# A change to a kernel

A Trainium2 kernel in raw Bass. Each change is traced through the code before it is run; then its result is given, and at the end why.

## The inputs

From the reference program:

~~~python
D_MODEL = 1024
BATCH = 1
SEQ = 512
DEPTH = 1
HEAD_DIM = 64
N_HEADS_NSA = 8
N_KV_NSA = 2
GROUP_NSA = N_HEADS_NSA // N_KV_NSA
N_HEADS_FOX = 8
MIX_WIDTH = (N_HEADS_NSA + N_HEADS_FOX) * HEAD_DIM
NSA_Q_W = N_HEADS_NSA * HEAD_DIM
NSA_KV_W = N_KV_NSA * HEAD_DIM
FOX_W = N_HEADS_FOX * HEAD_DIM
PROJ_SIZES = (NSA_Q_W, NSA_KV_W, NSA_KV_W, NSA_KV_W, NSA_KV_W, NSA_KV_W, NSA_KV_W,
              3 * N_HEADS_NSA, FOX_W, FOX_W, FOX_W, N_HEADS_FOX)
IN_WIDTH = sum(PROJ_SIZES)
D_FF = 2816
D_PLE = 256
ROPE_THETA = 500000.0
ROT_DIM = HEAD_DIM // 4
CMP_BLOCK = 32
CMP_STRIDE = 16
CMP_HIDDEN = 256
SEL_BLOCK = 64
SEL_TOPK = 16
WINDOW = 512
NSA_Q_BLOCK = 32
FOX_Q_BLOCK = 128
FORCED_SCORE = 1e6
EPS = 1e-6
NEG = -1e30
N_META = 16
HGRN_HEADS = 8
HGRN_EXPAND = 128
HGRN_FDIM = HGRN_HEADS * HGRN_EXPAND
HGRN_VDIM = D_MODEL
HGRN_HEAD_V = HGRN_VDIM // HGRN_HEADS
CONV_DIM = D_MODEL
CONV_WIDTH = 3
FFN_CONV_WIDTH = 3
CHUNK = 64
IN_TOTAL = sum(IN_SIZES)
def setup_inputs(seed=0):
    out = dict(first_inputs(seed))
    for name, value in second_inputs(seed + 1).items():
        if name != "x":
            out[name + "_2"] = value
    return out
def setup_inputs(seed=0):
    import zlib
    import numpy as np
    out = dict(_drawn_inputs(seed))
    spreads = {}
    factors = {'q_norm_nsa': 2.757,
     'k_norm_cmp': 3.819,
     'k_norm_slc': 5.796,
     'k_norm_win': 6.628,
     'cmp_pos_k': 8.0,
     'cmp_pos_v': 3.469,
     'ffn2_norm': 3.491,
     'ple_gate_norm': 6.872,
     'ple_norm': 2.844,
     'lb_param_2': 8.0,
     'attn_norm_w_2': 4.246,
     'hgrn_norm_w_2': 61.747,
     'ffn_norm_w_2': 26.692,
     'ffn_conv_b_2': 40.075,
     'final_norm_w_2': 7.79}
    for name, (base, spread) in spreads.items():
        noise = np.random.default_rng([zlib.crc32(name.encode()), seed]).standard_normal(out[name].shape)
        drawn = base * np.exp(spread * noise) if base else spread * noise
        out[name] = jnp.asarray(drawn.astype(out[name].dtype))
    for name, factor in factors.items():
        out[name] = (out[name] * factor).astype(out[name].dtype)
    return out
~~~

## The kernel

This version passes the check below. Parts that the changes do not touch are left out, as marked.

~~~python
from contextlib import ExitStack
import concourse.bass as bass
from concourse import mybir
F32 = mybir.dt.float32
F32R = mybir.dt.float32r
U8 = mybir.dt.uint8
ACT = mybir.ActivationFunctionType
ALU = mybir.AluOpType
AX_X = mybir.AxisListType.X
P = 128
D = 1024
KD = D // P
S = 512
M = 16
T = M + S
TT = S // P
# ... lines 17 to 19 left out
NH = 8
# ... lines 21 to 26 left out
UNIT = 2048
# ... lines 28 to 32 left out
QA, KC, GA_C, QF, FL_C = 0, 512, 1280, 1304, 2840
U_QA, U_KC, U_VC, U_KS, U_VS, U_KW, U_VW, U_QF, U_KF, U_VF = 0, 4, 5, 6, 7, 8, 9, 10, 14, 18
U_N = 22
# ... lines 36 to 38 left out
W_DN1 = W_UP1 + 22
W_IN1 = W_DN1 + 11
W_OUT1 = W_IN1 + 12
W_UP2 = W_OUT1 + 4
W_DN2 = W_UP2 + 22
W_PLG = W_DN2 + 11
W_PLP = W_PLG + 4
W_IN2 = W_PLP + 1
W_OUT2 = W_IN2 + 36
W_UP3 = W_OUT2 + 4
# ... lines 49 to 54 stand in the diff
     ("out_norm_nsa", 4), ("out_norm_fox", 4), ("attn_norm_w_2", 8), ("ffn_norm_w_2", 8),
     ("ffn_conv_b_2", 22), ("hgrn_norm_w_2", 1)],
# ... lines 57 to 60 left out
NROWS = [sum(n for _, n in r) for r in ROWS]
NROWS[2] += len(HEAD_ROWS)
def column(name, c=0):
    for t, rows in enumerate(ROWS):
        at = 0
# ... lines 66 to 68 left out
            at += k
        if t == 2:
# ... lines 71 to 77 stand in the diff
FOX_STEPS = [(hh, i, 0) for hh in range(4) for i in range(TT)]
STEPS = 2 * len(NSA_STEPS) + 2 * len(FOX_STEPS)
# ... lines 80 to 100 left out
LEVEL_SEQ = level_sequence()
# ... lines 102 to 107 left out
def build(nc, a, out):
    ctx = ExitStack()
    with ctx:
# ... lines 111 to 117 left out
        def at(name, shape, off, dt=F32):
            return nc.alloc_sbuf_tensor_at(name, shape, dt, offset=base + off)
        def sb(name, shape, dt=F32):
            n = 1 if dt == U8 else 4
            for x in shape[1:]:
                n *= x
            return at(name, shape, area(n), dt)
        h = sb("h", [P, KD, T])
        XN = area(2 * KD * T * 4)
        xh = at("xh", [P, KD, T], XN, F32R)
        xl = at("xl", [P, KD, T], XN + KD * T * 4, F32R)
        raw = sb("raw", [P, 2, UNIT])
        whi = sb("whi", [P, 2, UNIT], F32R)
        wlo = sb("wlo", [P, 2, UNIT], F32R)
        TMP = area(4 * T * 4)
        tmp = at("tmp", [P, 4, T], TMP)
        ident = sb("ident", [P, P])
        causal = sb("causal", [P, P])
        headones = sb("headones", [P, P])
        rot = sb("rot", [P, P])
# ... lines 138 to 140 left out
        cmpneg = sb("cmpneg", [P, TT, 32])
        cmprow = sb("cmprow", [P, TT])
        levelmask = sb("levelmask", [P, 8, P], U8)
        cols = sb("cols", [P, 3, P])
# ... lines 145 to 151 stand in the diff
        lbt = sb("lbt", [P, 4, 8])
        ttm = sb("ttm", [P, 2, VH, 8])
        AR = area(2 * FT * S * 4)
# ... lines 155 to 161 left out
        R2 = AR + U_N * S * 4
        w1 = at("w1", [P, 2, 16, CH], R2)
        blk = at("blk", [P, 2, 16, NKV, 32], R2 + 32768)
        vtok = at("vtok", [P, TT, 768], R2)
        otok = at("otok", [P, TT, D], R2 + 12288)
        prob = at("prob", [P, 3, S], R2 + 28672)
        probT = at("probT", [P, 3, TT, P], R2 + 34816)
        hid = at("hid", [P, 2, 2, NKV, 32], R2 + 40960)
        kcmp = at("kcmp", [P, 64], R2 + 41984)
# ... lines 171 to 177 stand in the diff
        qst = at("qst", [P, 2, S], XN + 8192)
        cst = at("cst", [8, 4, S], XN + 12288)
        cum = at("cum", [8, S], XN + 20480)
# ... lines 181 to 186 stand in the diff
        eT = at("eT", [P, KD, S], AR + 16384)
        p_tok = at("p_tok", [P, TT, DP], AR + 32768)
# ... lines 189 to 204 left out
        ps = ctx.enter_context(nc.psum_tensor("ps", [P, 8, 512], F32))
        def sem(name):
            return ctx.enter_context(nc.semaphore(name))
        const_in = sem("const_in"); ident_in = sem("ident_in"); levels_in = sem("levels_in"); rows_in = sem("rows_in"); x_in = sem("x_in")
        raw_in = [sem("raw_in0"), sem("raw_in1")]
        cmp_in = sem("cmp_in"); p_in = sem("p_in"); gain_in = sem("gain_in"); stored = sem("stored")
# ... lines 211 to 217 stand in the diff
        acth_done = sem("acth_done"); actl_done = sem("actl_done")
        conv_in = sem("conv_in"); conv_step = sem("conv_step")
        u_ready = sem("u_ready"); gatep_done = sem("gatep_done")
        usq = sem("usq"); ussq = sem("ussq"); ustd = sem("ustd"); urstd = sem("urstd")
        urb = sem("urb"); unorm = sem("unorm"); urot = sem("urot"); rope_step = sem("rope_step")
# ... lines 223 to 229 stand in the diff
        o_step = sem("o_step"); o_done = sem("o_done")
        osq_done = sem("osq_done"); ostd = sem("ostd"); orstd = sem("orstd"); oscaled = sem("oscaled")
        otr = sem("otr")
        pT_done = sem("pT_done"); pT_cp = sem("pT_cp"); ph_ready = sem("ph_ready"); pl_ready = sem("pl_ready")
        gate_ready = sem("gate_ready"); e_mm = sem("e_mm"); e_ready = sem("e_ready")
        sig_done = sem("sig_done"); p2_step = sem("p2_step"); p2_free = sem("p2_free")
        lev_cp = sem("lev_cp"); hsq = sem("hsq"); hssq = sem("hssq"); hstd = sem("hstd"); hrstd = sem("hrstd")
        hrb = sem("hrb"); h2_step = sem("h2_step")
        vev = sem("vev"); k_ready = sem("k_ready"); az = sem("az")
        lev_mm = sem("lev_mm"); lev_sel = sem("lev_sel"); lev_up = sem("lev_up")
        amx_mm = sem("amx_mm"); amx_cp = sem("amx_cp"); o2_mm = sem("o2_mm"); o2_cp = sem("o2_cp")
        fT = sem("fT"); fsq = sem("fsq"); fstd = sem("fstd"); frstd = sem("frstd"); f_ready = sem("f_ready")
# ... lines 242 to 247 left out
        WHOLE = [(M, S, 0)]
        BOTH = [(0, HB, 0), (HB, HB, 1)]
        CONV = [(M - 4, 258, 0), (M + 254, 258, 1)]
        SSQ, RB = 5, 6
# ... lines 252 to 256 left out
        def _(sp):
            def const(dst, src):
                sp.dma_start(dst, src).then_inc(const_in, 16)
# ... lines 260 to 262 left out
            sp.dma_start(meta_tok[:], a["meta_tokens_2"]).then_inc(x_in, 16)
            sp.dma_start(levels_f[:], a["k_levels"]).then_inc(levels_in, 16)
            for t, rows in enumerate(ROWS):
                r = 0
                for name, n in rows:
                    src = a[name]
                    for _ in range(len(src.shape) - 1):
                        src = src.flatten_outer_dims() if len(src.shape) > 2 else src
                    if len(src.shape) == 2:
                        src = src.rearrange("a b -> (a b)")
                    sp.dma_start(rows_t[r:r + n, t, :], src.rearrange("(a b) -> a b", b=P)).then_inc(rows_in, 16)
                    r += n
            for name in HEAD_ROWS:
                for half in range(2):
                    sp.dma_start(rows_t[r:r + 1, 2, half * HD:(half + 1) * HD], a[name]).then_inc(rows_in, 16)
                r += 1
            const(causal[:], a["k_causal"])
            const(headones[:], a["k_headones"])
            const(rot[:], a["k_rot"])
            const(cosb[:], a["k_cos"])
# ... lines 283 to 289 stand in the diff
                sp.dma_start(w_view(raw, slot, kt), src).then_inc(raw_in[slot], 16)
            def col_unit(name):
# ... lines 292 to 309 left out
            def square(first, name):
                w = col_unit(name)
                s = first % 2
                with sp.Fori(0, 2) as i:
                    for e in range(2):
                        load(first + 2 * i + e, (s + e) % 2, KD, w((2 * i + e) * UC))
            up(W_UP1, "ffn1_wg", "ffn1_wu")
            down(W_DN1, "ffn1_wd")
            w = col_unit("w_in")
            s = W_IN1 % 2
            with sp.Fori(0, 2) as i:
                for e in range(2):
# ... lines 322 to 331 stand in the diff
            sp.wait_ge(h_ready, 2 * KD)
            for n, name in enumerate(("cmp_k_w1", "cmp_v_w1")):
                sp.dma_start(w1[:, n], a[name][0].rearrange("(k p) n -> p k n", p=P)).then_inc(cmp_in, 16)
            for n, name in enumerate(("cmp_k_w2", "cmp_v_w2")):
                sp.dma_start(w2[:, n], a[name][0].rearrange("(k p) n -> p k n", p=P)).then_inc(cmp_in, 16)
            square(W_OUT1, "w_out")
            up(W_UP2, "ffn2_wg", "ffn2_wu")
            down(W_DN2, "ffn2_wd")
            sp.wait_ge(h_ready, 4 * KD)
            sp.dma_start(p_tok[:], a["p"][0, 0].rearrange("(i p) n -> p i n", p=P)).then_inc(p_in, 16)
            square(W_PLG, "ple_w_gate")
            load(W_PLP, W_PLP % 2, 2, a["ple_w_proj"][0].rearrange("(k p) n -> p k n", p=P))
            w = col_unit("w_in_2")
            s = W_IN2 % 2
            for n, (c0, c1) in enumerate(((C_Q, C_F), (C_G, C_GA), (C_C, C_X), (C_B, C_GB))):
                with sp.Fori(0, 4) as i:
                    load(W_IN2 + 8 * n + 2 * i, s, KD, w(c0 + i * UC))
                    load(W_IN2 + 8 * n + 2 * i + 1, 1 - s, KD, w(c1 + i * UC))
            with sp.Fori(0, 2) as i:
                for e in range(2):
                    load(W_IN2 + 32 + 2 * i + e, (s + e) % 2, KD, w(C_V + (2 * i + e) * UC))
            square(W_OUT2, "w_out_2")
# ... lines 354 to 356 left out
            sp.wait_ge(h_ready, 7 * KD)
            sp.dma_start(gainb[:], a["final_norm_w_2"].rearrange("(a n) -> a n", a=1).to_broadcast([P, D])).then_inc(gain_in, 16)
            for i in range(TT):
                sp.wait_ge(f_ready, 2 * (i + 1))
                sp.dma_start(out[0, i * P:(i + 1) * P, :], y_tok[:, i, :]).then_inc(stored, 16)
            sp.wait_ge(stored, 16 * TT)
        @block.gpsimd
        def _(pool):
            nc.gpsimd.memset(ones1[:], 1.0).then_inc(setup, 1)
# ... lines 366 to 369 left out
            def lo(u, slot, n=UNIT):
                pool.wait_ge(hi_ready, u + 1)
                nc.gpsimd.tensor_tensor(wlo[:, slot, 0:n], raw[:, slot, 0:n], whi[:, slot, 0:n].bitcast(F32),
                                        ALU.subtract).then_inc(lo_ready, 1)
            def lo_run(u0, u1):
                s = u0 % 2
                with pool.Fori(0, (u1 - u0) // 2) as i:
                    for e in range(2):
                        lo(u0 + 2 * i + e, (s + e) % 2)
# ... lines 379 to 385 stand in the diff
            def hi(u, slot, landed, used=None, n=UNIT):
                act.wait_ge(raw_in[slot], landed)
                if used is not None:
                    act.wait_ge(tiles_done, used)
                nc.scalar.activation(whi[:, slot, 0:n], raw[:, slot, 0:n], ACT.Copy).then_inc(hi_ready, 1)
# ... lines 391 to 395 left out
            def hi_one(u, n=UNIT):
                if u < W_END:
                    hi(u, u % 2, raw_count(u), used_count(u - 2) if u >= 2 else None, n)
            def squares(m, ready, src, c0):
# ... lines 400 to 408 stand in the diff
            def norm(m, v, w, x_only):
                c0 = M if x_only else 0
                squares(m, lambda n: (h_ready, KD * w + n + 1), lambda n: h[:, n, c0:T], c0)
                for n in range(KD):
                    act.wait_ge(normed, KD * v + n + 1)
                    nc.scalar.activation(xh[:, n, c0:T], tmp[:, n % 4, c0:T], ACT.Copy).then_inc(xh_ready, 1)
            def ffn_up(g, first, conv=False):
                with act.Fori(0, F // UC) as i:
                    t0 = tile0(first) + 4 * i
                    hi_pair(first, i)
                    for j in range(2):
                        act.wait_ge(tiles_done, t0 + j + 1)
                        if conv:
                            nc.scalar.activation(tmp[:, j, M - 4:T].rearrange("p (a b) -> p a b", a=2),
                                                 ps[:, 2 * j:2 * j + 2, 0:258], ACT.Copy).then_inc(conv_in, 1)
                        else:
                            nc.scalar.activation(tmp[:, j, M:T], ps[:, j, :], ACT.Silu).then_inc(gate_done, 1)
# ... lines 426 to 433 left out
            def ffn_down(first):
                with act.Fori(0, 5) as i:
                    hi_pair(first, i)
                hi_one(first + 11)
            def square(first):
                with act.Fori(0, 2) as i:
                    hi_pair(first, i)
            act.wait_ge(setup, 4)
            for t in range(3):
                act.wait_ge(colsT, t + 1)
                nc.scalar.activation(cols[:, t, 0:NROWS[t]], ps[:, t, 0:NROWS[t]], ACT.Copy).then_inc(cols_ready, 1)
            hi_one(0)
            act.wait_ge(tiles_done, 1)
            nc.scalar.activation(h[:, :, 0:M], ps[:, 3, 0:KD * M].rearrange("p (n m) -> p n m", n=KD), ACT.Copy).then_inc(meta_ready, 1)
            for n in range(KD):
                act.wait_ge(xT, n + 1)
                nc.scalar.activation(h[:, n, M:T], ps[:, (n + 4) % 8, :], ACT.Copy).then_inc(h_ready, 1)
# ... lines 451 to 454 left out
            ffn_down(W_DN1)
            norm(1, 1, 1, True)
            t0 = tile0(W_IN1)
            with act.Fori(0, 2) as i:
                hi_pair(W_IN1, i)
# ... lines 460 to 472 stand in the diff
                    act.wait_ge(tiles_done, t0 + 12 + 4 * i + j + 1)
                    nc.scalar.activation(uT[:, bass.ds(U_QF + 4 * i + j, 1), :], ps[:, j:j + 1, :], ACT.Copy).then_inc(u_ready, 1)
            act.wait_ge(u_ready, U_N + 1)
            for n, t in enumerate(NORMED):
                if n >= 4:
                    act.wait_ge(ussq, n - 3)
                nc.scalar.activation(tmp[:, n % 4, 0:S], uT[:, t, :], ACT.Square).then_inc(usq, 1)
            act.wait_ge(ussq, len(NORMED))
            nc.scalar.activation(std[:, 0:112], ps[:, 7, 0:112], ACT.Sqrt, bias=epsc[:, 0:1], scale=1.0 / HD).then_inc(ustd, 1)
            for n, t in enumerate((U_VC, U_KC)):
                if t == U_KC:
                    act.wait_ge(rope_step, 3 * ROPED.index(t) + 3)
                for par in range(2):
                    for g in range(NKV):
# ... lines 487 to 494 stand in the diff
            nc.scalar.activation(flg[:, 0, :], flg[:, 1, :], ACT.Ln, bias=1.0).then_inc(fl_step, 1)
# ... lines 496 to 503 left out
            nc.scalar.activation(kcsq[:], ps[:, 6, 256:320], ACT.Square).then_inc(cmp_sq, 1)
            nc.scalar.activation(vcmp[:], ps[0:32, 6, 320:448].rearrange("p (g d) -> p g d", g=NKV), ACT.Copy).then_inc(cmp_sq, 1)
            act.wait_ge(cmp_mm, 4)
            nc.scalar.activation(kcr[:], ps[:, 6, 448:512], ACT.Sqrt, bias=epsc[:, 0:1], scale=1.0 / HD).then_inc(cmp_sq, 1)
            for n in range(6):
                act.wait_ge(vtr, n + 1)
                nc.scalar.activation(vtok[:, :, n * P:(n + 1) * P], ps[:, 2 + n % 2, :].rearrange("p (i d) -> p i d", i=TT),
                                     ACT.Copy).then_inc(v_ready, 1)
# ... lines 512 to 634 left out
            for n in range(VH):
                act.wait_ge(normed, 6 * KD + n + 1)
                nc.scalar.activation(xh[:, n, :], tmp[:, n % 4, :], ACT.Copy).then_inc(xh_ready, 1)
# ... lines 638 to 641 left out
            for i in range(TT):
                for e in range(2):
# ... lines 644 to 647 left out
                    nc.scalar.activation(tmp[:, 0, 0:S], ps[:, n, :], ACT.Square, accum_out=rstd[:, n:n + 1]).then_inc(fsq, 1)
            act.wait_ge(fsum, 1)
            nc.scalar.activation(std[:, 0:TT], std[:, 8:8 + TT], ACT.Sqrt, bias=epsc[:, 0:1], scale=1.0 / D).then_inc(fstd, 1)
        @block.vector
        def _(dve):
            def split_lo(v, n, c0):
# ... lines 654 to 659 stand in the diff
            def norm(m, v, gain, x_only):
                c0 = M if x_only else 0
                rsqrt(m, 1 if x_only else 0)
                dve.wait_ge(rb_done, m + 1)
                for n in range(KD):
                    if n >= 4:
                        dve.wait_ge(xl_ready, KD * v + n - 3)
                    if x_only:
                        nc.vector.scalar_tensor_tensor(tmp[:, n % 4, M:T], h[:, n, M:T], col(gain, n), ps[:, RB, :],
                                                       ALU.mult, ALU.mult).then_inc(normed, 1)
                    else:
                        nc.vector.scalar_tensor_tensor(halves(tmp[:, n % 4, :]), halves(h[:, n, :]), col(gain, n),
                                                       ps[:, RB:RB + 2, 0:HB], ALU.mult, ALU.mult).then_inc(normed, 1)
# ... lines 673 to 675 left out
            def ffn_up(g, first, conv=False):
                with dve.Fori(0, F // UC) as i:
                    t0 = tile0(first) + 4 * i
                    if conv:
                        for j in range(2):
# ... lines 681 to 686 left out
                            nc.vector.tensor_scalar(y, at_[:, M:T], wc(2), bc, ALU.mult, ALU.add).then_inc(conv_step, 1)
                            dve.wait_ge(conv_step, s0 + 1)
                            nc.vector.scalar_tensor_tensor(y, at_[:, M - 1:T - 1], wc(1), y, ALU.mult, ALU.add).then_inc(conv_step, 1)
                            dve.wait_ge(conv_step, s0 + 2)
                            nc.vector.scalar_tensor_tensor(y, at_[:, M - 2:T - 2], wc(0), y, ALU.mult, ALU.add).then_inc(conv_step, 1)
                    for j in range(2):
                        dve.wait_ge(gate_done, FT * g + 2 * i + j + 1)
                        dve.wait_ge(tiles_done, t0 + 2 + j + 1)
                        nc.vector.tensor_tensor(tmp[:, 2 + j, 0:S], tmp[:, j, M:T], ps[:, 4 + 2 * j if conv else 2 + j, :],
                                                ALU.mult).then_inc(prod_done, 1)
                        dve.wait_ge(acth_done, FT * g + 2 * i + j + 1)
# ... lines 698 to 708 stand in the diff
            t, r = column("lb_param_2")
            l0, l1 = cols[:, t, r:r + 8], cols[:, t, r + 8:r + 16]
# ... lines 711 to 715 left out
            nc.vector.tensor_tensor(lbt[:, 2, :], lbt[:, 0, :], lbt[:, 1, :], ALU.add).then_inc(lb_step, 1)
            dve.wait_ge(lb_step, 3)
            nc.vector.reciprocal(lbt[:, 3, :], lbt[:, 2, :]).then_inc(lb_step, 1)
            dve.wait_ge(lb_step, 4)
# ... lines 720 to 728 stand in the diff
            dve.wait_ge(q_scaled, 2)
            for n, t in enumerate(NORMED):
# ... lines 731 to 735 left out
            for n, t in enumerate(ROPED):
                if t in NORMED:
                    dve.wait_ge(unorm, NORMED.index(t) + 1)
                nc.vector.tensor_tensor(tmp[:, n % 2, 0:S], uT[:, t, :], cosb[:], ALU.mult).then_inc(rope_step, 1)
                dve.wait_ge(urot, n + 1)
# ... lines 741 to 750 stand in the diff
                dve.wait_ge(blk_cp, 4 * (n + 1))
                t, r = column("cmp_pos_v" if kind else "cmp_pos_k")
                pos = cols[:, t, r:r + 16].unsqueeze(2).to_broadcast([P, 16, NC])
                for g in range(NKV):
                    nc.vector.tensor_tensor(blk[:, kind, :, g, 0:NC], blk[:, kind, :, g, 0:NC], pos, ALU.add).then_inc(blk_ready, 1)
            dve.wait_ge(fl_step, 2)
            nc.vector.scalar_tensor_tensor(flg[:, 1, :], flg[:, 2, :], 0.0, flg[:, 0, :], ALU.min, ALU.subtract).then_inc(fl_v, 1)
            dve.wait_ge(fl_v, 3)
            nc.vector.tensor_tensor_scan(cum[:], ones1[0:8, 0:1].to_broadcast([8, S]), flg[:, 1, :], 0.0,
                                         ALU.mult, ALU.add).then_inc(fl_v, 1)
            dve.wait_ge(cmp_sq, 3)
            nc.vector.reciprocal(kcr[:], kcr[:]).then_inc(cmp_step, 1)
            dve.wait_ge(cmp_step, 1)
# ... lines 764 to 770 stand in the diff
            def attention(n0, steps, fox):
                NS = len(steps)
                with dve.Fori(0, 2) as it:
                    s0 = n0 + NS * it
                    t0 = 3 * n0 + 3 * NS * it
                    if fox:
                        for hh in range(4):
                            nc.vector.tensor_scalar(cst[:, hh, :], cum[:], ident[0:8, bass.ds(4 * it + hh, 1)], None,
                                                    ALU.mult).then_inc(c_staged, 1)
                    for s in range(NS + 2):
# ... lines 781 to 786 left out
                        if s >= 2:
# ... lines 788 to 803 left out
                            else:
                                dve.wait_ge(o_done, s0 + q)
                                nc.vector.scalar_tensor_tensor(o, ps[:, 6 + q % 2, 0:HD], rg, o, ALU.mult, ALU.add).then_inc(o_done, 1)
# ... lines 807 to 809 left out
            nc.vector.reciprocal(rstd[:, 0:8], std[:, 0:8]).then_inc(orstd, 1)
            dve.wait_ge(orstd, 1)
            for n in range(2 * TT):
                o = otok[:, n // 2, n % 2 * S:(n % 2 + 1) * S]
# ... lines 814 to 838 stand in the diff
            def tile_of(buf, i, j):
                return buf[:, bass.ds(2 * i + j, 1), :].rearrange("p a (b c) -> p (a b) c", b=2)
            t2 = [halves(tmp[:, j, :]) for j in range(4)]
            for n in range(4):
                s1 = 4 * (2, 1, 1, 1)[n]
                with dve.Fori(0, 4) as i:
                    t0 = tile0(W_IN2) + 16 * n + 4 * i
                    f0 = P2 + 16 * n + 4 * i
                    if n == 0:
# ... lines 848 to 850 left out
                        for j in range(2):
                            dve.wait_ge(sig_done, 4 * i + j + 3)
                            nc.vector.tensor_scalar(Fg[:, bass.ds(2 * i + j, 1), :], tmp[:, 2 + j:3 + j, :], lb[:, 1, bass.ds(2 * i + j, 1)],
                                                    lb[:, 0, bass.ds(2 * i + j, 1)], ALU.mult, ALU.add).then_inc(p2_free, 1)
# ... lines 855 to 899 left out
            for lv in range(-1, LEVELS):
                while idx < len(LEVEL_SEQ) and LEVEL_SEQ[idx][0] == lv:
                    _, n, bank = LEVEL_SEQ[idx]
# ... lines 903 to 921 left out
                else:
                    src = Tod if lv % 2 else Tev
# ... lines 924 to 943 left out
            nc.vector.reciprocal(rstd[:, 0:40], std[:, 0:40]).then_inc(hrstd, 1)
            for n in range(KD):
# ... lines 946 to 948 left out
                dve.wait_ge(hrb, n + 1)
# ... lines 950 to 953 left out
                nc.vector.tensor_tensor(tmp[:, n % 4, :], tmp[:, n % 4, :], GA[:, n, :], ALU.mult).then_inc(h2_step, 1)
                dve.wait_ge(h2_step, 2 * n + 2)
                nc.vector.tensor_tensor(tmp[:, n % 4, :], tmp[:, n % 4, :], YB[:, n, :], ALU.add).then_inc(normed, 1)
# ... lines 957 to 965 stand in the diff
            dve.wait_ge(fsq, 2 * TT)
            sums = rstd[:, 0:2 * TT].rearrange("p (i e) -> p i e", e=2)
            nc.vector.tensor_tensor(std[:, 8:8 + TT], sums[:, :, 0], sums[:, :, 1], ALU.add).then_inc(fsum, 1)
            dve.wait_ge(fstd, 1)
            nc.vector.reciprocal(rstd[:, 8:8 + TT], std[:, 0:TT]).then_inc(frstd, 1)
# ... lines 971 to 977 left out
        def _(pe):
            mm = nc.tensor.matmul
# ... lines 980 to 989 left out
            X = (xh, xl)
            def pair(u, p, free, ready=None, banks=1, splits=(WHOLE, WHOLE)):
                for half in range(2):
                    pe.wait_ge(lo_ready, u + half + 1)
                    for e in range(2):
                        j = 2 * half + e
# ... lines 996 to 1017 stand in the diff
                    return last
                mm(ps[:, bank, 0:M], colof(0)[0:M].to_broadcast([M, P]), ident[0:M, 0:M], start=True, stop=True)
                for i in range(TT):
                    c = M + i * P
                    while c < M + (i + 1) * P:
                        b = c // HB
                        end = min(M + (i + 1) * P, (b + 1) * HB)
                        at_ = c - M - i * P
                        last = mm(ps[:, bank + b, c - b * HB:end - b * HB], colof(1 + i).to_broadcast([P, P]),
                                  ident[:, at_:at_ + end - c], start=True, stop=True)
                        c = end
                return last
# ... lines 1030 to 1043 left out
            def ffn_down(g, first):
                s = first % 2
                def unit(u, slot, k, start=False, stop=False):
                    pe.wait_ge(lo_ready, u + 1)
                    pe.wait_ge(actl_done, FT * g + k + 2)
                    wh, wl = w_view(whi, slot, 2), w_view(wlo, slot, 2)
                    for n in range(KD):
                        for e in range(2):
                            for q, (w, x) in enumerate(((wh, act_h), (wl, act_h), (wh, act_l))):
                                last = mm(ps[:, (n + 5) % 8, :], w[:, e, n * P:(n + 1) * P],
                                          x[:, bass.ds(k + e, 1), :].rearrange("p a s -> p (a s)"),
                                          start=(start and e == 0 and q == 0), stop=(stop and e == 1 and q == 2))
                        if stop:
                            last.then_inc(tiles_done, 1)
                    if not stop:
                        last.then_inc(tiles_done, 2)
                pe.wait_ge(prod_done, FT * (g + 1))
                unit(first, s, 0, start=True)
                with pe.Fori(0, 4) as i:
                    for e in range(2):
                        unit(first + 1 + 2 * i + e, (s + 1 + e) % 2, 4 * i + 2 + 2 * e)
                unit(first + 9, (s + 9) % 2, 18)
                unit(first + 10, s, 20, stop=True)
            def square(first, v, ready, w, banks=1, splits=(WHOLE, WHOLE)):
                for i in range(2):
                    pair(first + 2 * i, first % 2,
                         (lambda j: pe.wait_ge(ready, w + j + 1)) if i else None, v if i == 0 else None, banks, splits)
            pe.wait_ge(ident_in, 16)
            pe.wait_ge(rows_in, 16 * N_ROWS)
            for t in range(3):
                nc.tensor.transpose(ps[:, t, 0:NROWS[t]], rows_t[0:NROWS[t], t, :], ident[0:NROWS[t], 0:NROWS[t]]).then_inc(colsT, 1)
# ... lines 1075 to 1078 left out
            for n in range(KD):
# ... lines 1080 to 1083 left out
                    pe.wait_ge(meta_ready, 1)
                for i in range(TT):
# ... lines 1086 to 1095 stand in the diff
            pe.wait_ge(lo_ready, W_IN1 + 5)
            for e in range(2):
                pe.wait_ge(u_ready, 4 + e + 1)
# ... lines 1099 to 1111 stand in the diff
                pair(W_IN1 + 6 + 2 * i, s, lambda j: pe.wait_ge(u_ready, 8 + 4 * i + j))
            pe.wait_ge(const_in, 16 * N_CONST)
            two = headones[:, 0:P:HD]
            for n in range(len(NORMED)):
                pe.wait_ge(usq, n + 1)
                for i in range(TT):
                    last = mm(ps[:, 7, 28 * i + 2 * n:28 * i + 2 * n + 2], tmp[:, n % 4, i * P:(i + 1) * P], two, start=True, stop=True)
# ... lines 1119 to 1126 stand in the diff
                    pe.wait_ge(unorm, NORMED.index(t) + 1)
                if n >= 2:
                    pe.wait_ge(rope_step, 3 * n - 4)
                mm(ps[:, 4 + n % 2, :], rot[:], uT[:, t, :], start=True, stop=True).then_inc(urot, 1)
# ... lines 1131 to 1230 left out
            for n in range(KD):
                if n >= 4:
                    pe.wait_ge(normed, 2 * KD + n - 3)
                for i in range(TT):
# ... lines 1235 to 1244 stand in the diff
                for i in range(TT):
                    last = nc.tensor.transpose(ps[:, 4 + e, i * P:(i + 1) * P], p_tok[:, i, e * P:(e + 1) * P], ident[:])
# ... lines 1247 to 1250 left out
            wh, wl = w_view(whi, W_PLP % 2, 2), w_view(wlo, W_PLP % 2, 2)
            for n in range(KD):
                for k in range(2):
                    for q, (w, x) in enumerate(((wh, p_h), (wl, p_h), (wh, p_l))):
# ... lines 1255 to 1262 stand in the diff
                def step(i, ready):
                    pair(W_IN2 + 8 * n + 2 * i, s, lambda j: pe.wait_ge(p2_free, P2 + 16 * n + 4 * i - 4 + need[j]), ready, 2, (BOTH, BOTH))
# ... lines 1265 to 1271 left out
            for u in range(4):
# ... lines 1273 to 1277 left out
                for g in range(TT + 1):
                    c0 = 0 if g == 0 else M + (g - 1) * P
# ... lines 1280 to 1312 left out
            for n in range(VH):
# ... lines 1314 to 1330 left out
                mm(ps[:, 4, n * M:(n + 1) * M], V[0:M, 0, f], Am[:, n, :], start=True, stop=True).then_inc(o2_mm, 1)
            for n in range(VH):
                pe.wait_ge(hsq, n + 1)
                for i in range(TT + 1):
                    c0 = 0 if i == 0 else M + (i - 1) * P
                    last = mm(ps[:, 5, n * 5 + i:n * 5 + i + 1], tmp[:, n % 4, c0:c0 + P], ones1[:], start=True, stop=True)
                last.then_inc(hssq, 1)
            pe.wait_ge(hrstd, 1)
# ... lines 1339 to 1348 stand in the diff
                for e in range(2):
                    n = 2 * i + e
                    pe.wait_ge(h_ready, 7 * KD)
                    for c in range(4):
                        last = nc.tensor.transpose(ps[:, n, c * P:(c + 1) * P], h[:, 4 * e + c, M + i * P:M + (i + 1) * P], ident[:])
                    last.then_inc(fT, 1)
_IN = ["x", "p", "ffn1_norm", "ffn1_wg", "ffn1_wu", "ffn1_wd", "mix_norm", "w_in", "b_forget", "q_norm_nsa",
# ... lines 1356 to 1406 left out
~~~

## The check

Each version is built for the chip and then run in the instruction-level simulator with its race detector on. The run must end, and the outputs must be finite and agree with the reference within bounds. A version can fail by a data race, a semaphore race, a deadlock, NaN or inf, wrong values, a read of memory that it has not written, or a refusal by the build. The simulator fills memory that was never written with NaN and refuses most reads of bytes that still belong to an earlier tile.

## Change 1, to the kernel above

~~~diff
--- before.py
+++ after.py
@@ -49,6 +49,7 @@
 W_DN3 = W_UP3 + 22
 W_END = W_DN3 + 11
 GATE_UNIT = W_IN1 + 5
+FL0 = 32
 C_Q, C_F, C_V, C_G, C_B, C_C, C_X, C_GA, C_GB = [D * n for n in range(9)]
 ROWS = [
     [("ffn1_norm", 8), ("mix_norm", 8), ("ffn2_norm", 8), ("ple_gate_norm", 8), ("ple_norm", 8),
@@ -71,7 +72,7 @@
             return t, at + HEAD_ROWS.index(name)
     raise KeyError(name)
 def raw_count(u):
-    return 16 * (u // 2 + 1) + (16 if u >= GATE_UNIT and u % 2 == GATE_UNIT % 2 else 0)
+    return 16 * (u // 2 + 1) + (32 if u >= GATE_UNIT and u % 2 == GATE_UNIT % 2 else 0)
 def used_count(u):
     return 1 + 2 * (u + 1) + 6 * sum(u >= w for w in (W_DN1 + 10, W_DN2 + 10, W_PLP, W_DN3 + 10))
 NSA_STEPS = [(hh, i, b) for hh in range(4) for i in range(TT) for b in (0, 1, 2)]
@@ -145,7 +146,7 @@
         ones1 = sb("ones1", [P, 1])
         epsc = sb("epsc", [P, 1])
         negones = sb("negones", [8, P])
-        forget_b = sb("forget_b", [8, 1])
+        forget_b = sb("forget_b", [FL0 + NH, 1])
         std = sb("std", [P, 112])
         rstd = sb("rstd", [P, 112])
         lb = sb("lb", [P, 2, 8])
@@ -171,7 +172,7 @@
         kcsq = at("kcsq", [P, 64], R2 + 42240)
         kcr = at("kcr", [P, 64], R2 + 42496)
         vcmp = at("vcmp", [32, NKV, HD], R2 + 42752)
-        gsig = at("gsig", [P, TT, 32], R2 + 43264)
+        gsig = at("gsig", [P, TT, 24], R2 + 43264)
         w2 = at("w2", [P, 2, 2, HD], R2 + 43776)
         stat = at("stat", [P, 4, 4], R2 + 44800)
         kD = at("kD", [P, 2, NKV, S], XN)
@@ -181,6 +182,7 @@
         flg = at("flg", [8, 3, S], XN + 22528)
         kst = at("kst", [P, 2, S], XN + 22528)
         osq = at("osq", [P, S], XN + 28672)
+        gateT1 = at("gateT1", [FL0 + NH, S], R2 + 40960)
         kcst = at("kcst", [P, 32], XN + 30720)
         vcst = at("vcst", [32, HD], XN + 30848)
         gateT = at("gateT", [P, KD, S], AR)
@@ -211,7 +213,7 @@
         hi_ready = sem("hi_ready"); lo_ready = sem("lo_ready"); tiles_done = sem("tiles_done")
         setup = sem("setup"); colsT = sem("colsT"); cols_ready = sem("cols_ready")
         xT = sem("xT"); meta_ready = sem("meta_ready"); hid_zero = sem("hid_zero"); gc_ready = sem("gc_ready"); e_step = sem("e_step"); fsum = sem("fsum"); lb_step = sem("lb_step"); lb_exp = sem("lb_exp"); q_scaled = sem("q_scaled")
-        h_ready = sem("h_ready"); sq_ready = sem("sq_ready"); ssq_done = sem("ssq_done")
+        h_ready = sem("h_ready"); sq_ready = sem("sq_ready"); sq_added = sem("sq_added"); ssq_done = sem("ssq_done")
         std_ready = sem("std_ready"); rstd_ready = sem("rstd_ready"); rb_done = sem("rb_done")
         normed = sem("normed"); xh_ready = sem("xh_ready"); xl_ready = sem("xl_ready")
         gate_done = sem("gate_done"); prod_done = sem("prod_done")
@@ -223,7 +225,7 @@
         kdup = sem("kdup"); vtr = sem("vtr"); v_ready = sem("v_ready")
         blk_cp = sem("blk_cp"); blk_ready = sem("blk_ready"); hid_mm = sem("hid_mm")
         hid_ready = sem("hid_ready"); cmp_mm = sem("cmp_mm"); cmp_sq = sem("cmp_sq"); cmp_step = sem("cmp_step")
-        g_ready = sem("g_ready"); fl_mm = sem("fl_mm"); fl_step = sem("fl_step"); fl_v = sem("fl_v")
+        g_ready = sem("g_ready"); gate_mm = sem("gate_mm"); fl_step = sem("fl_step"); fl_v = sem("fl_v")
         q_staged = sem("q_staged"); c_staged = sem("c_staged")
         score_done = sem("score_done"); nmax_done = sem("nmax_done"); exp_done = sem("exp_done")
         trans_done = sem("trans_done"); ptev_done = sem("ptev_done"); pv_done = sem("pv_done")
@@ -283,7 +285,7 @@
             const(sinb[:], a["k_sin"])
             const(cmpneg[:], a["k_cmpneg"])
             const(cmprow[:], a["k_cmprow"])
-            const(forget_b[:], a["b_forget"].rearrange("a n -> n a"))
+            const(forget_b[FL0:FL0 + NH, :], a["b_forget"].rearrange("a n -> n a"))
             def load(u, slot, kt, src, free=True):
                 if free:
                     sp.wait_ge(lo_ready, u - 1)
@@ -322,10 +324,10 @@
                     load(W_IN1 + 2 * i + e, (s + e) % 2, KD, w((2 * i + e) * UC))
             load(W_IN1 + 4, s, KD, w(4 * UC))
             gate_w = a["w_in"][0].rearrange("(k p) n -> p k n", p=P)
-            gslot = raw[:, 1 - s, 0:KD * 32].rearrange("p (k n) -> p k n", k=KD)
+            gslot = raw[:, 1 - s, 0:KD * P].rearrange("p (k n) -> p k n", k=KD)
             sp.wait_ge(lo_ready, GATE_UNIT - 1)
-            sp.dma_start(gslot[:, :, 0:24], gate_w[:, :, GA_C:GA_C + 24]).then_inc(raw_in[1 - s], 16)
-            sp.dma_start(gslot[:, :, 24:32], gate_w[:, :, FL_C:FL_C + 8]).then_inc(raw_in[1 - s], 16)
+            for c0, c1, col0 in ((0, FL0, GA_C), (FL0, FL0 + NH, FL_C), (FL0 + NH, P, 0)):
+                sp.dma_start(gslot[:, :, c0:c1], gate_w[:, :, col0:col0 + c1 - c0]).then_inc(raw_in[1 - s], 16)
             with sp.Fori(0, 3) as i:
                 for e in range(2):
                     load(W_IN1 + 6 + 2 * i + e, (s + e) % 2, KD, w(QF + (2 * i + e) * UC))
@@ -379,7 +381,7 @@
                 if (u1 - u0) % 2:
                     lo(u1 - 1, (u1 - 1) % 2)
             lo_run(0, GATE_UNIT)
-            lo(GATE_UNIT, GATE_UNIT % 2, KD * 32)
+            lo(GATE_UNIT, GATE_UNIT % 2, KD * P)
             lo_run(GATE_UNIT + 1, W_END)
         @block.scalar
         def _(act):
@@ -400,9 +402,9 @@
                 for n in range(KD):
                     act.wait_ge(*ready(n))
                     if n >= 4:
-                        act.wait_ge(ssq_done, KD * m + n - 3)
-                    nc.scalar.activation(tmp[:, n % 4, c0:T], src(n), ACT.Square).then_inc(sq_ready, 1)
-                act.wait_ge(ssq_done, KD * (m + 1))
+                        act.wait_ge(sq_added, (KD - 1) * m + n - 3)
+                    nc.scalar.activation(tmp[:, n % 3 if n else 3, c0:T], src(n), ACT.Square).then_inc(sq_ready, 1)
+                act.wait_ge(ssq_done, m + 1)
                 first = 1 if c0 else 0
                 nc.scalar.activation(std[:, first:5], ps[:, SSQ, first:5], ACT.Sqrt, bias=epsc[:, 0:1],
                                      scale=1.0 / D).then_inc(std_ready, 1)
@@ -460,13 +462,13 @@
                 for j in range(4):
                     act.wait_ge(tiles_done, t0 + 4 * i + j + 1)
                     nc.scalar.activation(uT[:, bass.ds(4 * i + j, 1), :], ps[:, j:j + 1, :], ACT.Copy).then_inc(u_ready, 1)
-            hi_one(GATE_UNIT, KD * 32)
+            hi_one(GATE_UNIT, KD * P)
             hi_one(GATE_UNIT + 1)
             for j in range(2):
                 act.wait_ge(tiles_done, t0 + 8 + j + 1)
                 nc.scalar.activation(uT[:, 8 + j, :], ps[:, j, :], ACT.Copy).then_inc(u_ready, 1)
             act.wait_ge(tiles_done, used_count(GATE_UNIT))
-            nc.scalar.activation(gsig[:, :, :].rearrange("p i n -> p (i n)"), ps[:, 2, 0:TT * 32], ACT.Copy).then_inc(u_ready, 1)
+            nc.scalar.activation(gateT1[:], ps[0:FL0 + NH, 2, :], ACT.Copy).then_inc(u_ready, 1)
             with act.Fori(0, 3) as i:
                 hi_pair(W_IN1, i, 6)
                 for j in range(4):
@@ -487,8 +489,8 @@
                         s0 = uT[g * HD:(g + 1) * HD, t, par:par + 1]
                         win = bass.AP(tensor=s0.tensor, offset=s0.offset, ap=[s0.ap[0], [2, CB // 2], [CS, NC]])
                         nc.scalar.activation(blk[par * HD:(par + 1) * HD, 1 - n, :, g, 0:NC], win, ACT.Copy).then_inc(blk_cp, 1)
-            act.wait_ge(fl_mm, 2)
-            nc.scalar.activation(gsig[:, :, 0:24], gsig[:, :, 0:24], ACT.Sigmoid).then_inc(g_ready, 1)
+            act.wait_ge(gate_mm, 1)
+            nc.scalar.activation(gsig[:], ps[:, 7, 0:TT * 24].rearrange("p (i n) -> p i n", i=TT), ACT.Sigmoid).then_inc(g_ready, 1)
             act.wait_ge(fl_v, 2)
             nc.scalar.activation(flg[:, 1, :], flg[:, 0, :], ACT.Exp).then_inc(fl_step, 1)
             act.wait_ge(fl_step, 1)
@@ -654,6 +656,18 @@
                 dve.wait_ge(xh_ready, KD * v + n + 1)
                 nc.vector.tensor_tensor(xl[:, n, c0:T], tmp[:, n % 4, c0:T], xh[:, n, c0:T].bitcast(F32),
                                         ALU.subtract).then_inc(xl_ready, 1)
+            def add_square(m, n, c0):
+                dve.wait_ge(sq_ready, KD * m + n + 1)
+                if n > 1:
+                    dve.wait_ge(sq_added, (KD - 1) * m + n - 1)
+                nc.vector.tensor_tensor(tmp[:, 3, c0:T], tmp[:, 3, c0:T], tmp[:, n % 3, c0:T], ALU.add).then_inc(sq_added, 1)
+            def updates(m, x_only, update):
+                c0 = M if x_only else 0
+                for n in range(KD):
+                    update(n)
+                    if n > 1:
+                        add_square(m, n - 1, c0)
+                add_square(m, KD - 1, c0)
             def rsqrt(m, first):
                 dve.wait_ge(std_ready, m + 1)
                 nc.vector.reciprocal(rstd[:, first:5], std[:, first:5]).then_inc(rstd_ready, 1)
@@ -698,11 +712,16 @@
                         nc.vector.tensor_tensor(act_l[:, bass.ds(2 * i + j, 1), :], tmp[:, 2 + j:3 + j, 0:S],
                                                 act_h[:, bass.ds(2 * i + j, 1), :].bitcast(F32),
                                                 ALU.subtract).then_inc(actl_done, 1)
-            def ffn_down(first, scale):
-                for n in range(KD):
+            def ffn_down(first, scale, m=None):
+                def add(n):
                     dve.wait_ge(tiles_done, used_count(first + 9) + n + 1)
                     nc.vector.scalar_tensor_tensor(h[:, n, M:T], ps[:, (n + 5) % 8, :], scale, h[:, n, M:T],
                                                    ALU.mult, ALU.add).then_inc(h_ready, 1)
+                if m is None:
+                    for n in range(KD):
+                        add(n)
+                else:
+                    updates(m, True, add)
             dve.wait_ge(cols_ready, 3)
             for n in ("q_norm_nsa", "q_norm_fox"):
                 nc.vector.tensor_scalar(col(n), col(n), HD ** -0.5, None, ALU.mult).then_inc(q_scaled, 1)
@@ -720,9 +739,10 @@
             nc.vector.tensor_tensor(lb[:, 0, :], lbt[:, 0, :], lbt[:, 3, :], ALU.mult).then_inc(lb_step, 1)
             dve.wait_ge(lb_step, 5)
             nc.vector.tensor_scalar(lb[:, 1, :], lb[:, 0, :], -1.0, 1.0, ALU.mult, ALU.add).then_inc(p2_free, P2)
+            updates(0, True, lambda n: None)
             norm(0, 0, "ffn1_norm", True)
             ffn_up(0, W_UP1)
-            ffn_down(W_DN1, 0.5)
+            ffn_down(W_DN1, 0.5, 1)
             norm(1, 1, "mix_norm", True)
             dve.wait_ge(ustd, 1)
             nc.vector.reciprocal(rstd[:, 0:112], std[:, 0:112]).then_inc(urstd, 1)
@@ -741,10 +761,11 @@
                 nc.vector.tensor_tensor(tmp[:, 2 + n % 2, 0:S], ps[:, 4 + n % 2, :], sinb[:], ALU.mult).then_inc(rope_step, 1)
                 dve.wait_ge(rope_step, 3 * n + 2)
                 nc.vector.tensor_tensor(uT[:, t, :], tmp[:, n % 2, 0:S], tmp[:, 2 + n % 2, 0:S], ALU.add).then_inc(rope_step, 1)
+            dve.wait_ge(u_ready, 11)
+            nc.vector.tensor_scalar(flg[:, 2, :], gateT1[FL0:FL0 + NH, :], forget_b[FL0:FL0 + NH, 0:1], None, ALU.add).then_inc(fl_v, 1)
+            dve.wait_ge(gate_mm, 1)
+            dve.wait_ge(fl_v, 1)
             nc.vector.memset(hid[:], 0.0).then_inc(hid_zero, 1)
-            dve.wait_ge(fl_mm, 2)
-            nc.vector.tensor_scalar(flg[:, 2, :], ps[0:8, 7, :], forget_b[:, 0:1], None, ALU.add).then_inc(fl_v, 1)
-            dve.wait_ge(fl_v, 1)
             nc.vector.scalar_tensor_tensor(flg[:, 0, :], flg[:, 2, :], -1.0, flg[:, 2, :], ALU.mult, ALU.min).then_inc(fl_v, 1)
             for n in range(2):
                 kind = 1 - n
@@ -764,7 +785,7 @@
             nc.vector.scalar_tensor_tensor(kcmp[:], ps[:, 6, 256:320], col("k_norm_cmp"), kcr[:], ALU.mult, ALU.mult).then_inc(cmp_step, 1)
             dve.wait_ge(g_ready, 1)
             for i in range(TT):
-                gc = gsig[:, i, 0:24].rearrange("p (n c) -> p n c", c=3)[:, :, 0]
+                gc = gsig[:, i, :].rearrange("p (n c) -> p n c", c=3)[:, :, 0]
                 nc.vector.tensor_scalar(gc, gc, cmprow[:, i:i + 1], None, ALU.mult).then_inc(gc_ready, 1)
             dve.wait_ge(gc_ready, TT)
             dve.wait_ge(fl_v, 4)
@@ -814,25 +835,28 @@
                 nc.vector.tensor_scalar(o, o, rstd[:, n:n + 1], None, ALU.mult).then_inc(oscaled, 1)
             for n in range(KD):
                 split_lo(2, n, M)
-            for n in range(KD):
+            def add_attention(n):
                 dve.wait_ge(tiles_done, tile0(W_OUT1) + n + 1)
                 nc.vector.tensor_tensor(h[:, n, M:T], h[:, n, M:T], ps[:, n % 4, :], ALU.add).then_inc(h_ready, 1)
+            updates(2, True, add_attention)
             norm(2, 3, "ffn2_norm", True)
             ffn_up(1, W_UP2)
-            ffn_down(W_DN2, 0.5)
+            ffn_down(W_DN2, 0.5, 3)
             norm(3, 4, "ple_gate_norm", True)
             for e in range(2):
                 dve.wait_ge(ph_ready, e + 1)
                 nc.vector.tensor_tensor(p_l[:, e, :], ps[:, 4 + e, :], p_h[:, e, :].bitcast(F32), ALU.subtract).then_inc(pl_ready, 1)
+            updates(4, True, lambda n: None)
             rsqrt(4, 1)
             dve.wait_ge(rb_done, 5)
-            for n in range(KD):
+            def add_embedding(n):
                 t = eT[:, n, :]
                 nc.vector.scalar_tensor_tensor(t, t, col("ple_norm", n), ps[:, RB, :], ALU.mult, ALU.mult).then_inc(e_step, 1)
                 dve.wait_ge(e_step, 2 * n + 1)
                 nc.vector.tensor_tensor(t, t, gateT[:, n, :], ALU.mult).then_inc(e_step, 1)
                 dve.wait_ge(e_step, 2 * n + 2)
                 nc.vector.tensor_tensor(h[:, n, M:T], h[:, n, M:T], t, ALU.add).then_inc(h_ready, 1)
+            updates(5, False, add_embedding)
             norm(5, 5, "attn_norm_w_2", False)
             def bank2(j):
                 return ps[:, 2 * j:2 * j + 2, 0:HB]
@@ -957,9 +981,10 @@
                 if n:
                     split_lo(6, n - 1, 0)
             split_lo(6, KD - 1, 0)
-            for n in range(KD):
+            def add_mixed(n):
                 dve.wait_ge(tiles_done, tile0(W_OUT2) + n + 1)
                 nc.vector.tensor_tensor(halves(h[:, n, :]), halves(h[:, n, :]), bank2(n % 4), ALU.add).then_inc(h_ready, 1)
+            updates(6, False, add_mixed)
             norm(6, 7, "ffn_norm_w_2", False)
             ffn_up(2, W_UP3, conv=True)
             ffn_down(W_DN3, 1.0)
@@ -996,22 +1021,16 @@
                         if free is not None:
                             free(j)
                         tile_mm(j, e, (p + half) % 2, X, splits[half], banks, ready if j == 0 else None)
-            def norm_stats(m, w, x_only):
+            def norm_stats(m, x_only):
                 c0s = [0] * (not x_only) + [M + i * P for i in range(TT)]
                 f = 1 if x_only else 0
-                for n in range(KD):
-                    pe.wait_ge(sq_ready, KD * m + n + 1)
-                    if n == 0 and w is not None:
-                        pe.wait_ge(h_ready, KD * w + (7 if w == 5 else 1))
-                    for i, c0 in enumerate(c0s):
-                        last = mm(ps[:, SSQ, f + i:f + i + 1], tmp[:, n % 4, c0:c0 + P], ones1[:],
-                                  start=(n == 0 and i == 0), stop=(n == KD - 1), skip_group_check=True)
-                    last.then_inc(ssq_done, 1)
+                pe.wait_ge(sq_added, (KD - 1) * (m + 1))
+                for i, c0 in enumerate(c0s):
+                    last = mm(ps[:, SSQ, f + i:f + i + 1], tmp[:, 3, c0:c0 + P], ones1[:], start=True, stop=True)
+                last.then_inc(ssq_done, 1)
                 pe.wait_ge(rstd_ready, m + 1)
-                if w is not None:
-                    pe.wait_ge(h_ready, KD * w + KD)
-                spread(rstd, lambda i: rstd[:, i:i + 1], x_only, RB).then_inc(rb_done, 1)
-            def spread(_, colof, x_only, bank):
+                spread(lambda i: rstd[:, i:i + 1], x_only, RB).then_inc(rb_done, 1)
+            def spread(colof, x_only, bank):
                 if x_only:
                     for i in range(TT):
                         last = mm(ps[:, bank, i * P:(i + 1) * P], colof(1 + i).to_broadcast([P, P]), ident[:], start=True, stop=True)
@@ -1086,10 +1105,10 @@
                     last = nc.tensor.transpose(ps[:, b, i * P:(i + 1) * P], x_tok[:, i, n * P:(n + 1) * P], ident[:])
                 last.then_inc(xT, 1)
             pe.wait_ge(setup, 3)
-            norm_stats(0, 0, True)
+            norm_stats(0, True)
             ffn_up(0, 0, W_UP1)
             ffn_down(0, W_DN1)
-            norm_stats(1, 1, True)
+            norm_stats(1, True)
             s = W_IN1 % 2
             pair(W_IN1, s, None, 1)
             pair(W_IN1 + 2, s, lambda j: pe.wait_ge(u_ready, j + 1))
@@ -1099,13 +1118,10 @@
                 tile_mm(e, e, s, X, WHOLE, 1)
             pe.wait_ge(lo_ready, GATE_UNIT + 1)
             pe.wait_ge(u_ready, 7)
-            gh, gl = [w[:, 1 - s, 0:KD * 32].rearrange("p (k n) -> p k n", k=KD) for w in (whi, wlo)]
-            for i in range(TT):
-                c = slice(M + i * P, M + (i + 1) * P)
-                for k in range(KD):
-                    for q, (w, x) in enumerate(((gh, xh), (gl, xh), (gh, xl))):
-                        last = mm(ps[:, 2, i * 32:(i + 1) * 32], x[:, k, c], w[:, k, :],
-                                  start=(k == 0 and q == 0), stop=(k == KD - 1 and q == 2))
+            gh, gl = [w[:, 1 - s, 0:KD * P].rearrange("p (k n) -> p k n", k=KD) for w in (whi, wlo)]
+            for k in range(KD):
+                for q, (w, x) in enumerate(((gh, xh), (gl, xh), (gh, xl))):
+                    last = mm(ps[:, 2, :], w[:, k, :], x[:, k, M:T], start=(k == 0 and q == 0), stop=(k == KD - 1 and q == 2))
             last.then_inc(tiles_done, 2)
             pe.wait_ge(u_ready, 11)
             with pe.Fori(0, 3) as i:
@@ -1119,8 +1135,8 @@
                 last.then_inc(ussq, 1)
             pe.wait_ge(urstd, 1)
             for i in range(TT):
-                last = nc.tensor.transpose(ps[0:8, 7, i * P:(i + 1) * P], gsig[:, i, 24:32], ident[:])
-            last.then_inc(fl_mm, 2)
+                last = nc.tensor.transpose(ps[:, 7, i * 24:(i + 1) * 24], gateT1[0:24, i * P:(i + 1) * P], ident[0:24, 0:24])
+            last.then_inc(gate_mm, 1)
             def turned(n):
                 t = ROPED[n]
                 if t in NORMED:
@@ -1235,10 +1251,10 @@
                     last = nc.tensor.transpose(ps[:, 4 + n % 4, i * P:(i + 1) * P], otok[:, i, n * P:(n + 1) * P], ident[:])
                 last.then_inc(otr, 1)
             square(W_OUT1, 2, h_ready, 2 * KD)
-            norm_stats(2, 2, True)
+            norm_stats(2, True)
             ffn_up(1, 3, W_UP2)
             ffn_down(1, W_DN2)
-            norm_stats(3, 3, True)
+            norm_stats(3, True)
             square(W_PLG, 4, gate_ready, 0)
             pe.wait_ge(p_in, 16)
             for e in range(2):
@@ -1255,8 +1271,8 @@
                         last = mm(ps[:, (n + 6) % 8, :], w[:, k, n * P:(n + 1) * P], x[:, k, :], start=(k == 0 and q == 0), stop=(k == 1 and q == 2))
                 last.then_inc(tiles_done, 1)
             pe.wait_ge(e_ready, KD)
-            norm_stats(4, None, True)
-            norm_stats(5, 4, False)
+            norm_stats(4, True)
+            norm_stats(5, False)
             s = W_IN2 % 2
             for n in range(4):
                 need = (2, 4, 2, 4) if n == 2 else (1, 2, 3, 4)
@@ -1339,10 +1355,10 @@
             for n in range(VH):
                 if n >= 2:
                     pe.wait_ge(h2_step, 2 * (n - 2) + 1)
-                spread(None, lambda i: rstd[:, n * 5 + i:n * 5 + i + 1], False, 6 if n % 2 == 0 else 2).then_inc(hrb, 1)
+                spread(lambda i: rstd[:, n * 5 + i:n * 5 + i + 1], False, 6 if n % 2 == 0 else 2).then_inc(hrb, 1)
             pe.wait_ge(h2_step, 2 * VH)
             square(W_OUT2, 6, h_ready, 5 * KD, 2, (BOTH, BOTH))
-            norm_stats(6, 5, False)
+            norm_stats(6, False)
             ffn_up(2, 7, W_UP3, conv=True)
             ffn_down(2, W_DN3)
             for i in range(TT):
~~~

### Trace

**Step 1. Inventory, in diff order.**
- `FL0 = 32`: a new constant.
- `raw_count`: the extra term for the gate slot goes from 16 to 32 (`raw_in`).
- `forget_b` becomes [40, 1].
- `gsig` shrinks to [P, 4, 24] at R2+43264. New `gateT1` [40, 512] at R2+40960.
- New semaphore `sq_added`. `fl_mm` is replaced by `gate_mm`.
- SP: `forget_b` lands in partitions 32 to 39; the gate weights come by three DMAs into raw[:, 1-s, 0:1024].
- Pool and ACT gate unit: width KD*P = 1024.
- ACT `squares`: slot order 3,1,2,0,1,2,0,1, and waits on `sq_added` and on `ssq_done` m+1.
- ACT: `gateT1` from bank 2, `gsig` from bank 7.
- DVE: `add_square`, `updates`, `ffn_down` with m, seven `updates` calls, the forget bias read from `gateT1`, `hid` memset moved.
- PE: `norm_stats` with one matmul per token tile, `spread` with one argument fewer, gate matmuls transposed, gate transposes into bank 7.

**Step 2. Gate weight load.** The DMAs cover columns 0:32 from GA_C, 32:40 from FL_C and 40:128 from 0 (88 columns). Every column of each 128-wide k block is written, so `hi` reads no unwritten bytes. The slot has the ordinary increment for each of its earlier units, then 48 instead of 16 here, so the total is 16*(u//2+1)+32. The wait takes the full sum, so partial completions among the three DMAs cannot satisfy it. The next load of the slot waits for `lo_ready` at GATE_UNIT+1, after both readers of raw.

**Step 3. Gate matmul.** `mm(ps[:, 2, :], w[:, k, :], x[:, k, M:T], ...)` has a 128 x 128 stationary and 512 moving columns, one full bank. 24 products form one group, starting at k=0,q=0 and ending at k=7,q=2. Bank 2 was last read for uT tile 6, and `pe.wait_ge(u_ready, 7)` covers that. Rows 0:24 are the gates, 24:32 are finite q columns, 32:40 are the forget logits. `tiles_done` still rises by 2, which suits `used_count`.

**Step 4. Does `gateT1` collide with neighbours?** It spans R2+40960 to R2+43008, over `hid` (to 41984), `kcmp`, `kcsq`, `kcr`, and half of `vcmp`. `blk` and `probT` end at 40960, and `gsig` starts at 43264. Earlier FFN data in the area is finished with before the W_IN1 tiles that ACT waits for. The later overlap is `hid`: its memset now follows `dve.wait_ge(gate_mm, 1)` (PE has read) and `dve.wait_ge(fl_v, 1)` (DVE has read). The `kcsq`, `vcmp` and `kcr` writes follow compression matmuls that consume `hid`. The intermediate `hid` lines are left out.

**Step 5. Forget bias operands.** Input and pointer scalar both start at partition 32, output at partition 0, eight channels. Only one SBUF tensor input exists, so the two-input quadrant hazard of the Trainium skill's VectorE page does not arise. ACT increments `u_ready` to 11 with the `gateT1` copy (8+2+1), and DVE waits for 11. `flg` lies inside xl's range; DVE reaches this write only after all `urot` waits, and PE issued the rotations behind every W_IN1 matmul.

**Step 6. Bank 7.** The statistics in columns 0:112 are read by the Sqrt, and `pe.wait_ge(urstd, 1)` follows it. The transposes take [24,128] to [128,24] at columns 0:96, and `gate_mm` lets ACT read. Formerly DVE read this bank before `blk_ready`; now ACT reads it after its block copies. Could the hidden MLP matmuls, released by `blk_ready`, write bank 7 meanwhile? Their lines are left out. The printed compression results use bank 6 from 256 up, and 256 columns of `hid` values fit below them; nothing printed puts them in bank 7. P·V writes at bank 6 + q%2 need exponentials that ACT issues after `gsig`. No printed line shows a conflict.

**Step 7. Squares, by hand for m=1.** ACT writes n=0 to slot 3, n=1 to 1, n=2 to 2, n=3 to 0. n=4 reuses slot 1 and waits `sq_added` 7+1, the add of n=1. n=7 reuses slot 1 after 7+4, the add of n=4. DVE's add n waits `sq_ready` 8+n+1 and, above n=1, `sq_added` 7+n-1, which orders the in-place chain on slot 3. The total is 14, exactly what PE awaits. For m=0 these become 7, and for m=6, 49. `ssq_done` rises once per norm and is waited as m+1.

**Step 8. Early write of slot 3.** It used to be written fourth and is now first. For m=1 it waits `h_ready` 9, a DVE increment after all of `ffn_up`. For m=2 and 6 the `split_lo` reads precede the updates on DVE. For m=4, PE's projection needs `pl_ready`, behind norm 3's reads. For m=5, ACT has waited `ssq_done` 5, which covers PE's read of slot 3 and all adds. None is open.

**Step 9. Removed PE waits on `h_ready`.** Banks 5, 6 and 7 hold data that DVE updates read. The final add waits for ACT's square of tile 7, which needs the last h update, so `sq_added` 7(m+1) carries all updates. For m=0 bank 5 is read by ACT's copy of x tile 1, earlier on ACT than the squares. For m=4 `e_ready` KD stands before. Each `start=True, stop=True` matmul has its own column; clearing bits leaves the other columns' data alone, as the Trainium skill's PSUM page says.

**Step 10. Can the interleaving deadlock?** DVE does updates 0, 1, 2, then add 1. In `square(W_OUT1)`, PE's second pair needs `h_ready` 16+j+1, so tiles 6 and 7 need updates 2 and 3. Must ACT convert a unit needing tile 7 before squaring? `hi_one(first + 11)` after five `hi_pair` trips, and GATE_UNIT = W_IN1+5 after two, show a lookahead of one unit. So `square` ends at first+4, which awaits unit first+2, tiles 4 and 5, released by updates 0 and 1. ACT then squares n=0,1, DVE adds 1 and goes on to update 3, which frees tile 7. The last trip, update 7 then adds 6 and 7, follows likewise. W_OUT2 has the same counts, with two banks per tile. ACT's call lines there are left out. `ffn_down` tiles wait for no update, and m=0 and m=4 have none.

**Step 11. Widths and values.** x_only norms use M:T throughout; m=5 and m=6 use 0:T with columns 0:5 in PSUM. The sum of eight squared tiles dotted with ones equals the former accumulation. `gsig[:, i, :]` splits as 8 x 3 as before. No printed reference to `fl_mm` or the old `spread` signature remains.

**Step 12. Weighing.** No fault was found. The riskiest access is `gateT1` laid over `hid`, closed by the `gate_mm` and `fl_v` waits before the memset; next is the DVE–ACT–PE cycle at W_OUT1, closed by the one-unit lookahead. Residual doubt sits in left-out bank 7 users. The forecast is that the version passes.

Verdict before the run: it passes the check (chance of passing: 85 in 100).

### Result

The version deadlocked.

~~~text
DeadlockException: Deadlock detected!
simulate(): machine quiescent with 40 timeline(s) still parked — deadlock:
  core 0 I-1890: parked on SemWait { wait: SyncWait { sync_type: semaphore, id: 105, ant_name: Some("raw_in0"), wait_mode: sem_ge_imm, wait_value: Some(704), wait_reg: None }, receive_overhead_ns: 4 }
  core 0 I-371: parked on SemWait { wait: SyncWait { sync_type: semaphore, id: 126, ant_name: Some("h_ready"), wait_mode: sem_ge_imm, wait_value: Some(32), wait_reg: None }, receive_overhead_ns: 0 }
  core 0 I-4613: parked on SemWait { wait: SyncWait { sync_type: semaphore, id: 127, ant_name: Some("sq_ready"), wait_mode: sem_ge_imm, wait_value: Some(26), wait_reg: None }, receive_overhead_ns: 7 }
  core 0 I-672: parked on SemWait { wait: SyncWait { sync_type: semaphore, id: 111, ant_name: Some("hi_ready"), wait_mode: sem_ge_reg, wait_value: None, wait_reg: Some("Pool_tmp_669") }, receive_overhead_ns: 35 }
  core 0 I-8756: parked on SemWait { wait: SyncWait { sync_type: semaphore, id: 128, ant_name: Some("sq_added"), wait_mode: sem_ge_imm, wait_value: Some(28), wait_reg: None }, receive_overhead_ns: 29 }
[cut]
~~~

## Trying a fix

Of 40 parked timelines the message shows five; the rest is cut. With likely `W_UP1 = 0`, `W_PLG` is 82, so `raw_in0` 704 = 16*42+32 is ACT waiting for that unit in `hi_one(first + 11)` at the end of `ffn_down(W_DN2)`. SP is at `sp.wait_ge(h_ready, 4 * KD)`, 32, ahead of `square(W_PLG, ...)`. DVE wants `sq_ready` 26 = 8*3+2 in `add_square(3, 1, ...)`, and has made only three of the eight h updates. ACT squares after `hi_one`, closing the ring. PE's `sq_added` 28 and Pool's `hi_ready` follow. `ffn_down(W_DN2, 0.5, 3)` set it off. The `W_PLG` loads must stop depending on all updates; `p_tok` lies in AR, so its wait stays. At m=1 the next weights precede SP's `h_ready` wait already.

~~~diff
--- before.py
+++ after.py
@@ -340,7 +340,7 @@
             up(W_UP2, "ffn2_wg", "ffn2_wu")
             down(W_DN2, "ffn2_wd")
+            square(W_PLG, "ple_w_gate")
             sp.wait_ge(h_ready, 4 * KD)
             sp.dma_start(p_tok[:], a["p"][0, 0].rearrange("(i p) n -> p i n", p=P)).then_inc(p_in, 16)
-            square(W_PLG, "ple_w_gate")
             load(W_PLP, W_PLP % 2, 2, a["ple_w_proj"][0].rearrange("(k p) n -> p k n", p=P))
             w = col_unit("w_in_2")
~~~

Unit `W_PLG` now needs only `lo_ready`, so ACT converts it, squares tile 1, and DVE finishes the updates. The later gate loads wait on conversions that need no `p_tok`; PE waits for `p_in` only after `square(W_PLG, 4, gate_ready, 0)`. The order of the weight loads and all counts stay, and `p_tok` keeps its guard. The remaining risk is a fault beyond norm 3, at m=5 or m=6, where some ACT lines are left out. Chance of passing: 85 in 100.

The patched version passed the check.

The pass confirms that the ring at norm 3 is open and that the later norms, which the deadlock had kept from running, bring no further fault; it was not run on a chip. The patch cures the fault and keeps `updates` whole. It gives up an early start of the `p_tok` load, which now stands behind the four `W_PLG` loads and their `lo_ready` waits. `W_UP1 = 0` was a guess at a left-out line, marked likely.

## Why change 1 failed

The deciding rule comes from the code: each queue stops at its wait, and every increment that the ring still needs lies behind one of these waits. The same SP and ACT lines were safe before the change, because DVE's eight h updates in `ffn_down` waited for no square, so `h_ready` reached SP's count whatever ACT was waiting for. A chip would most likely hang too (not run). The Trainium skill's page on debugging hangs lists unsatisfiable semaphore waits as a cause.

The trace in hindsight. Step 10 asked the right question and closed it too early. It says "`ffn_down` tiles wait for no update, and m=0 and m=4 have none". That looks only at PE's waits on DVE.

The step had even quoted `hi_one(first + 11)`, but used it only to derive the lookahead for `square`. It did not ask where the looked-ahead weights come from. No step visited SP's `sp.wait_ge(h_ready, 4 * KD)`, which in the failing version stood before `square(W_PLG, "ple_w_gate")`; the patched version swaps the two.

Both lines are printed. Following `ffn_down(W_DN2, 0.5, 3)` by hand gives 24+3 = 27 against 32. Step 9 traced `h_ready` only for removed PE waits, not for SP's waits, which stayed. Step 12's "No fault was found" falls with step 10. The recounts in steps 2 and 7 hold: the +32 term and the 7(m+1) totals agree with the values in the message.

To carry over. When a change makes an engine wait for another in the middle of a loop that raises a semaphore, list every waiter on that semaphore, the DMA-issuing queue included, and, where the count it waits for is not reached before the new wait, check that what it issues after its wait is not needed, through prefetch, by the engine now waited for before that engine can answer.
